# A change to a kernel

A Trainium2 kernel in raw Bass. Each change is traced through the code before it is run; then its result is given, and at the end why.

## The inputs

From the reference program:

~~~python
D_MODEL = 1024
BATCH = 1
SEQ = 1024
DEPTH = 1
DEC_BATCH = 8
DEC_SEQ = 8
PAST_LEN = 2048
PAGE_SIZE = 128
HEAD_DIM = 64
N_ATT_HEADS = 12
ATT_WIDTH = N_ATT_HEADS * HEAD_DIM
CONV_WIDTH = D_MODEL - ATT_WIDTH
MIX_WIDTH = ATT_WIDTH + CONV_WIDTH
CONV_K = 31
DILATED_BRANCHES = ((128, 1), (512, 4), (2048, 16))
MAX_WINDOW = 2048
N_BUCKETS = 32
MAX_EXACT = N_BUCKETS // 2
MAX_DISTANCE = 2048
N_MEM = 256
X_HEADS = 4
X_HEAD_DIM = D_MODEL // X_HEADS
D_FF = -(-(8 * D_MODEL) // (3 * 256)) * 256
EPS = 1e-6
ATT_SCALE = HEAD_DIM ** -0.5
X_SCALE = X_HEAD_DIM ** -0.5
kernel_name = 'hybrid_dilated_conformer_decoder_step'
_drawn_inputs = setup_inputs
def setup_inputs(seed: int = 0) -> dict:
    key = jax.random.key(seed)
    ks = jax.random.split(key, 32)
    f32 = jnp.float32
    buf_len = min(MAX_WINDOW, PAST_LEN)
    def nrm(k, shape, scale=1.0):
        return jax.random.normal(k, shape, f32) * scale
    def gain(k, shape):
        return 1.0 + 0.05 * jax.random.normal(k, shape, f32)
    return {
        'x_prompt': nrm(ks[0], (BATCH, SEQ, D_MODEL)),
        'x_sample': nrm(ks[1], (DEC_BATCH, DEC_SEQ, D_MODEL)),
        'mem_prompt': nrm(ks[2], (BATCH, N_MEM, D_MODEL)),
        'cache_win_k': nrm(ks[3], (DEPTH, DEC_BATCH, buf_len, N_ATT_HEADS, HEAD_DIM)),
        'cache_win_v': nrm(ks[4], (DEPTH, DEC_BATCH, buf_len, N_ATT_HEADS, HEAD_DIM)),
        'cache_conv': nrm(ks[5], (DEPTH, DEC_BATCH, CONV_K - 1, CONV_WIDTH), 0.5),
        'cache_mem_k': nrm(ks[6], (DEPTH, DEC_BATCH, N_MEM, X_HEADS, X_HEAD_DIM)),
        'cache_mem_v': nrm(ks[7], (DEPTH, DEC_BATCH, N_MEM, X_HEADS, X_HEAD_DIM)),
        'rpb_table': nrm(ks[8], (N_BUCKETS, N_ATT_HEADS), 0.5),
        'norm_mix_g': gain(ks[9], (DEPTH, D_MODEL)),
        'w_in': nrm(ks[10], (DEPTH, D_MODEL, 3 * ATT_WIDTH + 2 * CONV_WIDTH), D_MODEL ** -0.5),
        'conv_w': nrm(ks[11], (DEPTH, CONV_K, CONV_WIDTH), CONV_K ** -0.5),
        'conv_b': nrm(ks[12], (DEPTH, CONV_WIDTH), 0.02),
        'conv_ln_g': gain(ks[13], (DEPTH, CONV_WIDTH)),
        'conv_ln_b': nrm(ks[14], (DEPTH, CONV_WIDTH), 0.02),
        'w_out': nrm(ks[15], (DEPTH, MIX_WIDTH, D_MODEL), MIX_WIDTH ** -0.5),
        'norm_x_g': gain(ks[16], (DEPTH, D_MODEL)),
        'norm_mem_g': gain(ks[17], (DEPTH, D_MODEL)),
        'w_xq': nrm(ks[18], (DEPTH, D_MODEL, X_HEADS * X_HEAD_DIM), D_MODEL ** -0.5),
        'w_xk': nrm(ks[19], (DEPTH, D_MODEL, X_HEADS * X_HEAD_DIM), D_MODEL ** -0.5),
        'w_xv': nrm(ks[20], (DEPTH, D_MODEL, X_HEADS * X_HEAD_DIM), D_MODEL ** -0.5),
        'w_xo': nrm(ks[21], (DEPTH, X_HEADS * X_HEAD_DIM, D_MODEL), (X_HEADS * X_HEAD_DIM) ** -0.5),
        'norm_ffn_g': gain(ks[22], (DEPTH, D_MODEL)),
        'w_ffn_gate': nrm(ks[23], (DEPTH, D_MODEL, D_FF), D_MODEL ** -0.5),
        'w_ffn_up': nrm(ks[24], (DEPTH, D_MODEL, D_FF), D_MODEL ** -0.5),
        'w_ffn_down': nrm(ks[25], (DEPTH, D_FF, D_MODEL), D_FF ** -0.5),
        'norm_final_g': gain(ks[26], (D_MODEL,)),
    }
def setup_inputs(seed=0):
    import zlib
    import numpy as np
    out = dict(_drawn_inputs(seed))
    spreads = {}
    factors = {'conv_b': 4.631, 'conv_ln_g': 2.787, 'conv_ln_b': 8.0, 'norm_x_g': 8.0}
    for name, (base, spread) in spreads.items():
        noise = np.random.default_rng([zlib.crc32(name.encode()), seed]).standard_normal(out[name].shape)
        drawn = base * np.exp(spread * noise) if base else spread * noise
        out[name] = __import__('jax').numpy.asarray(drawn.astype(out[name].dtype))
    for name, factor in factors.items():
        out[name] = (out[name] * factor).astype(out[name].dtype)
    return out
~~~

## The kernel

This version passes the check below. Parts that the changes do not touch are left out, as marked.

~~~python
import math
from contextlib import ExitStack
import numpy as np
import concourse.bass as bass
from concourse import mybir
F32 = mybir.dt.float32
F32R = mybir.dt.float32r
ALU = mybir.AluOpType
ACT = mybir.ActivationFunctionType
AX = mybir.AxisListType
P = 128
D = 1024
KC = D // P
TP = 1024
NB, NI = 8, 8
TS = NB * NI
# ... lines 17 to 21 left out
HD, NH = 64, 12
AW = HD * NH
CW = D - AW
PAIRS = NH // 2
TAPS, HIST = 31, 30
BUF = 2048
# ... lines 28 to 35 left out
GL = ZERO + BUF + 16
STRIP = TP + 8
FAR, NEAR = 6, 4
KT = FAR + NEAR
NEAR0 = BUF - NEAR * P
FFT = FC // 2
def bucket_starts():
    def bucket(n):
        return n if n < 16 else min(31, 16 + int(math.log(n / 16) / math.log(128) * 16))
    return [next(n for n in range(BUF + 1) if bucket(n) >= b) for b in range(32)] + [BUF + 8]
# ... lines 46 to 50 left out
def layer_step(nc, A):
    ctx = ExitStack()
    with ctx:
        def sem(name):
            return ctx.enter_context(nc.semaphore(name))
# ... lines 56 to 68 left out
        q_blk = sb("q_blk", [P, PAIRS, NB, 32])
        ks_nat = sb("ks_nat", [TS, AW])
        vs_nat = sb("vs_nat", [P, AW])
        q_T = [xT[:, c, 0:TP] for c in range(PAIRS)]
        y_conv = xT[:, PAIRS:KC, :]
# ... lines 74 to 89 left out
        f_tab = sb("f_tab", [NH, BUF + 8], where=s0)
# ... lines 91 to 96 left out
        k_T = [sb(f"k_T{c}", [P, T], where=s_kv) for c in range(PAIRS)]
        v_nat = [sb(f"v_nat{c}", [P, QT, P], where=s_kv) for c in range(PAIRS)]
# ... lines 99 to 102 left out
        u_s = sb("u_s", [P, 2, NB, HIST + NI + 1], where=s1)
# ... lines 104 to 114 left out
        vn = sb("vn", [P, 4, KT, P], where=s2)
        srow = sb("srow", [P, KT * P + TS], where=s2)
        d_row = sb("d_row", [P, KT * P], where=s2)
        d_new = sb("d_new", [P, 2, TS], where=s2)
        pT_s = sb("pT_s", [P, KT + 1, P], where=s2)
# ... lines 120 to 130 left out
        d_strip = sb("d_strip", [P, BUF + NI], where=s2)
# ... lines 132 to 182 left out
        tools_f = norm_tools(s4, "f")
        act_hi = sb("act_hi", [P, 2, T], F32R, s4)
        act_lo = sb("act_lo", [P, 2, T], F32R, s4)
        gated = sb("gated", [P, 2, T], where=s4)
        f_th = sb("f_th", [P, T], where=s4)
        f_in = sb("f_in", [P, T], where=s4)
        factor = tools_f["tmp"][0]
        s4.close()
        s3.close()
        s5 = ExitStack()
        y_nat = [sb(f"y_nat{i}", [P, D], where=s5) for i in range(QT + 1)]
        s5.close()
        N_OUT = FIRST_QKV + 3 * PAIRS
        N_MEM = N_OUT + KC
        N_XQ = N_MEM + 2 * KC
        N_XO = N_XQ + KC
        N_FFN = N_XO + KC
        N_SLICES = N_FFN + 6 * FFT
        w_loaded = [sem(f"w_loaded{i}") for i in range(2)]
        w_ready = [sem(f"w_ready{i}") for i in range(2)]
        w_hi_done = sem("w_hi_done")
        w_used = [sem(f"w_used{i}") for i in range(2)]
        vec_loaded = sem("vec_loaded")
        vec_turned = sem("vec_turned")
        tab_loaded = sem("tab_loaded")
        tab_step = sem("tab_step")
        tab_stored = sem("tab_stored")
        gmix_loaded = sem("gmix_loaded")
        x_in = [sem(f"x_in{t}") for t in range(QT + 1)]
        x_loaded = [sem(f"x_loaded{i}") for i in range(3)]
        x_scaled = sem("x_scaled")
        x_rms = sem("x_rms")
        x_turned = sem("x_turned")
        hi_done = sem("hi_done")
        lo_done = sem("lo_done")
        tick = sem("tick")
        pool_step = sem("pool_step")
        s1a_over = sem("s1a_over")
        glu_ready = sem("glu_ready")
        a_done = sem("a_done")
        t_done = sem("t_done")
        dve_step = sem("dve_step")
        u_done = sem("u_done")
        cc_loaded = sem("cc_loaded")
        un_done = sem("un_done")
        qkv_ready = sem("qkv_ready")
        qkv_done = sem("qkv_done")
        kv_turned = sem("kv_turned")
        kv_done = sem("kv_done")
        v_out = sem("v_out")
        k_out = sem("k_out")
        conv_done = sem("conv_done")
        stored = sem("stored")
        ln_sums = sem("ln_sums")
        ln_act = sem("ln_act")
        ln_step = sem("ln_step")
# ... lines 239 to 244 stand in the diff
        sc_free = sem("sc_free")
        nm_ready = sem("nm_ready")
        ex_done = sem("ex_done")
        rr_done = sem("rr_done")
        t_full = [sem(f"t_full{i}") for i in range(3)]
        t_free = [sem(f"t_free{i}") for i in range(3)]
        st_ready = sem("st_ready")
        sr_done = sem("sr_done")
        snm_done = sem("snm_done")
        sx_done = sem("sx_done")
        srr_done = sem("srr_done")
        xr_turned = sem("xr_turned")
        xr_done = [sem(f"xr_done{i}") for i in range(2)]
        r_ready = sem("r_ready")
        r_added = sem("r_added")
        r_squared = sem("r_squared")
        r_summed = sem("r_summed")
        n_sum = sem("n_sum")
        n_rms = sem("n_rms")
        n_rinv = sem("n_rinv")
        n_diag = sem("n_diag")
        n_bc = sem("n_bc")
        n_tmp = sem("n_tmp")
        n_hi = sem("n_hi")
        n_lo = sem("n_lo")
        m_in = sem("m_in")
        m_step = sem("m_step")
        m_turned = sem("m_turned")
        m_hi_done = sem("m_hi_done")
        m_lo_done = sem("m_lo_done")
        m_read = sem("m_read")
        mw_hi = sem("mw_hi")
        m_kv_turned = sem("m_kv_turned")
        m_kv_done = sem("m_kv_done")
        mk_out = sem("mk_out")
        xq_ready = sem("xq_ready")
        xq_done = sem("xq_done")
        xs_ready = sem("xs_ready")
        xmx_done = sem("xmx_done")
        xe_done = sem("xe_done")
        xn_done = sem("xn_done")
        xt_turned = sem("xt_turned")
        xt_done = sem("xt_done")
        xv_ready = sem("xv_ready")
        xv_hi = sem("xv_hi")
        xv_lo = sem("xv_lo")
        c_in = [sem(f"c_in{i}") for i in range(4)]
        cq_ready = sem("cq_ready")
        ct_turned = [sem(f"ct_turned{i}") for i in range(2)]
        ct_done = [sem(f"ct_done{i}") for i in range(2)]
        cs_ready = sem("cs_ready")
        c_act = sem("c_act")
        c_dve = sem("c_dve")
        c_turned = sem("c_turned")
        co_ready = sem("co_ready")
        co_done = [sem(f"co_done{i}") for i in range(2)]
# ... lines 301 to 303 left out
        def own_head(h):
            return bank[h // 2][:, 256 * (h % 2):256 * (h % 2) + 256]\
                .rearrange("p (c b r) -> p c b r", c=2, b=4)[:, :, :, NI * h:NI * h + NI]
# ... lines 307 to 320 left out
        def proj_products(slot, rhs_hi, rhs_lo, groups, banks, chunks=KC):
            out = []
            for g, (t0, n) in enumerate(groups):
# ... lines 324 to 337 left out
        QKV = range(FIRST_QKV, FIRST_QKV + 3 * PAIRS)
# ... lines 339 to 349 left out
        STEPS, UNITS = 4 * PAIRS, 2 * PAIRS
# ... lines 351 to 391 left out
        def _(sp_):
# ... lines 393 to 428 left out
            sp_.dma_start(A["out_conv_s"][:, 0:HIST - NI, :], A["cache_conv3"][:, NI:HIST, :])\
# ... lines 430 to 442 left out
            sp_.dma_start(A["out_conv_s"][:, HIST - NI:HIST, :], us_nat[:, :]).then_inc(stored, 16)
# ... lines 444 to 451 left out
            third = (BUF - NI) // 3
            def keep_rows(b, of_values, part):
                src, dst = kept[of_values]
                row0 = b * BUF + part * third
                sp_.dma_start(dst[bass.ds(row0, third), :], src[bass.ds(row0 + NI, third), :]).then_inc(stored, 16)
            def store_v(c):
                sp_.wait_ge(kv_done, 6 * c + 6)
                sp_.dma_start(A["out_pv"].rearrange("(t p) c -> p t c", p=P)[:, :, c * P:(c + 1) * P],
                              v_nat[c][:, :, :]).then_inc(v_out, 16)
            def store_k(c):
                sp_.wait_ge(kv_done, 6 * c + 3)
# ... lines 463 to 465 left out
            for n in range(FIRST_QKV + 3, FIRST_QKV + 3 * PAIRS):
# ... lines 467 to 479 left out
            def load_sample_strip(c):
                for b in range(4):
                    for hh in range(2):
                        row = 32 * b + NI * hh
                        sp_.dma_start(d_strip[row:row + NI, :],
                                      bass.AP(tensor=A["g_scratch"].tensor, offset=(2 * c + hh) * GL + ZERO - 7,
                                              ap=[[1, NI], [1, BUF + NI]])).then_inc(d_loaded, 16)
            def load_far(rows, into, u, f0, f1, arrived):
                c, e = divmod(u, 2)
                cols = slice(c * P, (c + 1) * P)
                for b in range(4):
                    row0 = (4 * e + b) * BUF
                    groups = rows[row0:row0 + NEAR0, cols].rearrange("(g r) c -> g r c", r=16)
                    sp_.dma_start(into[0:96, b, 0:f1 - f0, :], groups[:, f0:f1, :]).then_inc(arrived, 16)
                groups = rows[4 * e * BUF:(4 * e + 4) * BUF, cols].rearrange("(b g r) c -> g b r c", b=4, r=16)
                for f in range(f0, f1):
                    g0 = 32 * (f // 2)
                    sp_.dma_start(into[96:P, :, f - f0, :], groups[g0:g0 + 32, :, 6 + f % 2, :]).then_inc(arrived, 16)
            def near_tiles(src, row0, t0, t1, c):
                return src[row0 + NEAR0 + t0 * P:row0 + NEAR0 + t1 * P, c * P:(c + 1) * P]\
                    .rearrange("(t p) c -> p t c", p=P)
            def load_keys(u, j):
                c, e = divmod(u, 2)
                buf, arrived = kb[(3 * u + j) % 2], kn_in[(3 * u + j) % 2]
                if j < 2:
                    load_far(ck_rows, buf, u, 4 * j, 4 + 2 * j, arrived)
                if j:
                    for b in range(4):
                        at, t0 = (2, 0) if j == 1 else (0, 2)
                        sp_.dma_start(buf[:, b, at:at + 2, :], near_tiles(ck_rows, (4 * e + b) * BUF, t0, t0 + 2, c))\
                           .then_inc(arrived, 16)
            def load_values(u):
                c, e = divmod(u, 2)
                load_far(cv_rows, vn, u, 0, FAR, vn_in)
                for b in range(4):
                    row0 = (4 * e + b) * BUF
                    sp_.dma_start(vn[:, b, FAR:KT, :], near_tiles(cv_rows, row0, 0, NEAR, c)).then_inc(vn_in, 16)
            def keys_turned(u, j):
                f = FILL[f"K{j}", u, 1 if j == 2 else 3]
                sp_.wait_ge(t_full[f % 3], f // 3 + 1)
            store_v(4)
            sp_.wait_ge(ln_step, 22)
            load_strips(0)
            sp_.wait_ge(d_made, 1)
            load_sample_strip(0)
            store_k(5)
            sp_.wait_ge(k_out, 96)
            load_keys(0, 0)
            sp_.wait_ge(kv_turned, 36)
            load_keys(0, 1)
            slot, use = weight_turn(N_OUT - 1)
            sp_.wait_ge(w_used[slot], use)
            load_values(0)
            store_v(5)
            for b in range(NB):
                sp_.dma_start(A["out_sk"][b, BUF - NI:BUF, :], ks_nat[b * NI:(b + 1) * NI, :]).then_inc(stored, 16)
                sp_.dma_start(A["out_sv"][b, BUF - NI:BUF, :], vs_nat[b * NI:(b + 1) * NI, :]).then_inc(stored, 16)
            for u in range(UNITS):
                keys_turned(u, 0)
                load_keys(u, 2)
                if u < UNITS - 1:
                    keys_turned(u, 1)
# ... lines 542 to 547 stand in the diff
                    if u % 2:
                        sp_.wait_ge(sc_free, 12 * (u + 1))
                        load_strips(u // 2 + 1)
                if u:
                    f = FILL["OS", u - 1, 0]
                    sp_.wait_ge(t_full[f % 3], f // 3 + 1)
                    load_values(u)
            for b in range(3):
                sp_.wait_ge(t_free[b], FILLS[b])
            sp_.dma_start(tools_x["tmp"][1][:, 0:D], A["norm_mem_g"].partition_broadcast(P)).then_inc(m_in, 16)
            for t in range(QT + 1):
                if t >= 6:
                    sp_.wait_ge(xr_turned, 2 * (t - 5))
                rows, src = (P, x_p[t * P:(t + 1) * P, :]) if t < QT else (TS, x_s)
                sp_.dma_start(xr_slot[t % 6][0:rows, :], src).then_inc(x_loaded[t // 3], 16)
            for t in range(2):
                sp_.wait_ge(xr_turned, 2 * (t + 7))
                sp_.dma_start(mn[:, t, :], A["mem_prompt"][t * P:(t + 1) * P, :]).then_inc(m_in, 16)
            def load_w_at(n, i, per, src):
                slot, use = weight_turn(n, i, per)
                hold(w_ready[slot], use - 1)
                sp_.dma_start(w_raw[slot][:, :].rearrange("p (k c) -> p k c", c=P), src)\
                   .then_inc(w_loaded[slot], 16)
            with sp_.Fori(1, KC // 2) as i:
                for c in range(2):
                    load_w_at(N_OUT + c, i, 2, A["w_out"][:, bass.ds((2 * i + c) * P, P)]
                              .rearrange("(k p) c -> p k c", p=P))
            def load_mem_w(i):
                for c, name in enumerate(("w_xk", "w_xv")):
                    load_w_at(N_MEM + c, i, 2, A[name][:, bass.ts(i, P)].rearrange("(k p) c -> p k c", p=P))
            for c, name in enumerate(("w_xk", "w_xv")):
                load_w(N_MEM + c, w_cols(A[name], 0))
            with sp_.Fori(1, KC) as i:
                load_mem_w(i)
            with sp_.Fori(0, KC // 2) as i:
                for c in range(2):
                    load_w_at(N_XQ + c, i, 2, A["w_xq"][:, bass.ds((2 * i + c) * P, P)]
                              .rearrange("(k p) c -> p k c", p=P))
            sp_.wait_ge(m_kv_done, 2 * KC + 2)
            sp_.dma_start(A["out_mv"].rearrange("(t p) c -> p t c", p=P), mv_nat[:, :, :]).then_inc(stored, 16)
            for c in range(2):
                load_w(N_XO + c, w_cols(A["w_xo"], c * P))
            for n in range(2 * NB):
                name, b = (("cache_mem_k", n) if n < NB else ("cache_mem_v", n - NB))
                if n < 4:
                    sp_.wait_ge(xs_ready, QT * (n + 1))
                elif n < NB + 4:
                    sp_.wait_ge(ct_turned[1], 2 * (n - 3))
                else:
                    sp_.wait_ge(co_ready, 2 * (n - NB - 3))
                sp_.dma_start(c_kv[n % 4][:, :, :], A[name][b, :, :].rearrange("(t p) c -> p t c", p=P))\
                   .then_inc(c_in[n % 4], 16)
            with sp_.Fori(1, KC // 2) as i:
                for c in range(2):
                    load_w_at(N_XO + c, i, 2, A["w_xo"][:, bass.ds((2 * i + c) * P, P)]
                              .rearrange("(k p) c -> p k c", p=P))
# ... lines 604 to 609 left out
                                  .rearrange("(k p) c -> p k c", p=P))
                        if batch is not None and k < 3:
                            keep_rows(batch, of_values, k)
            def load_down(n, i):
                for k in range(2):
                    if i is None:
                        src = A["w_ffn_down"][(FC - 2) * P:FC * P, k * 512:(k + 1) * 512]
                        slot, use = weight_turn(n + k)
                        sp_.wait_ge(w_ready[slot], use - 1)
                    else:
                        src = A["w_ffn_down"][bass.ds(i * (2 * P), 2 * P), k * 512:(k + 1) * 512]
                        slot, use = weight_turn(n + k, i, 6)
                        hold(w_ready[slot], use - 1)
                    sp_.dma_start(w_raw[slot][:, :].rearrange("p (k c) -> p k c", c=512),
                                  src.rearrange("(k p) c -> p k c", p=P)).then_inc(w_loaded[slot], 16)
            load_gate_up(N_FFN, None)
            with sp_.Fori(0, NB // 2) as i:
                for e in range(2):
                    load_gate_up(N_FFN + 4, 2 * i + e, i + NB // 2, e)
                    load_down(N_FFN + 8, 2 * i + e)
            with sp_.Fori(NB, FFT - 1) as i:
                load_gate_up(N_FFN + 4, i)
                load_down(N_FFN + 8, i)
            load_down(N_FFN + 6 * FFT - 2, None)
            for t in range(QT + 1):
                sp_.wait_ge(y_done[0], t + 1)
                sp_.wait_ge(y_done[1], t + 1)
                rows, dst = (P, A["out_yp"][t * P:(t + 1) * P, :]) if t < QT else (TS, A["out_ys"])
                sp_.dma_start(dst, y_nat[t][0:rows, :]).then_inc(stored, 16)
            sp_.wait_ge(mk_out, 16 * KC)
            sp_.wait_ge(v_out, 96)
            sp_.wait_ge(k_out, 96)
            sp_.wait_ge(stored, 16 * (3 + 2 * NB + 1 + 6 * NB + QT + 1))
        @block.gpsimd
        def _(pool):
            pool.memset(ident[:, :], 0.0).then_inc(pool_step, 1)
            pool.memset(ones[:, :], 1.0).then_inc(pool_step, 1)
            pool.memset(eps[:, :], EPS).then_inc(pool_step, 1)
            pool.memset(vec_nat[:, :], 0.0).then_inc(pool_step, 1)
            pool.wait_ge(pool_step, 1)
            pool.affine_select(out=ident[:, :], in_=ident[:, :], compare_op=ALU.not_equal, fill=1.0, base=0,
                               pattern=[[-1, P]], channel_multiplier=1).then_inc(pool_step, 1)
            pool.memset(q_blk[:, :, :, :], 0.0).then_inc(pool_step, 1)
            def split(slot, use, first=False, behind=0):
                pool.wait_ge(w_loaded[slot], 16 * use)
                if not first:
                    pool.wait_ge(w_used[slot], use - 1)
                    pool.sem_inc(tick, 1)
                pool.tensor_copy(w_hi[slot][:, :], w_raw[slot][:, :]).then_inc(w_hi_done, 1)
                pool.wait_ge(w_hi_done, 2 * use + (slot - 1 - behind))
                pool.tensor_tensor(w_lo[slot][:, :], w_raw[slot][:, :], w_hi[slot][:, :].bitcast(F32),
                                   ALU.subtract).then_inc(w_ready[slot], 1)
            for slot in range(2):
                split(slot, 1, True)
            with pool.Fori(2, N_OUT // 2 + 1) as use:
                for slot in range(2):
# ... lines 666 to 671 stand in the diff
            with pool.Fori(N_MEM // 2 + 1, N_XQ // 2 + 1) as use:
                for slot in range(2):
                    pool.wait_ge(mw_hi, 2 * use + (slot - 1 - N_MEM))
                    pool.tensor_tensor(w_lo[slot][:, :], w_raw[slot][:, :], w_hi[slot][:, :].bitcast(F32),
                                       ALU.subtract).then_inc(w_ready[slot], 1)
            with pool.Fori(N_XQ // 2 + 1, N_SLICES // 2 + 1) as use:
                for slot in range(2):
                    split(slot, use, behind=2 * KC)
        @block.tensor
        def _(pe):
            pe.wait_ge(pool_step, 5)
            def turn_x(t):
                rows = P if t < QT else TS
                pe.wait_ge(x_scaled, 2 * t + 2)
                for j in range(2):
                    if t >= 2:
                        pe.wait_ge(lo_done, 2 * (t - 2) + j + 1)
                    for i in range(4):
                        k = 4 * j + i
                        last = pe.transpose(bank[4 + 2 * (t % 2) + j][:, i * P:i * P + rows],
                                            x_nat[t][0:rows, k * P:(k + 1) * P], ident[0:rows, 0:rows])
                    last.then_inc(x_turned, 1)
            for t in range(3):
                turn_x(t)
            for e, (n, g) in enumerate(GLU):
                slot, use = weight_turn(n)
                pe.wait_ge(w_ready[slot], use)
                if n < 2:
                    t0, w = GROUPS[g]
                    pe.wait_ge(lo_done, 2 * ((t0 + w - 1) // P + 1))
                if e >= 4:
                    pe.wait_ge(*glu_out(e - 4))
                products = proj_products(slot, h_hi, h_lo, GROUPS[g:g + 1], bank[e % 4:e % 4 + 1])
                for third in range(3):
                    for _, out, w, r, start, stop in products[8 * third:8 * third + 8]:
                        last = pe.matmul(out, w, r, start=start, stop=stop)
                    if third == 2:
                        last.then_inc(*((glu_ready, 1) if g < 2 else (w_used[slot], 1)))
                    if (e, third) in TURN_AFTER:
                        turn_x(TURN_AFTER[e, third])
                if e == 3:
                    pe.wait_ge(vec_loaded, 16 * 7)
                    pe.wait_ge(lo_done, 2 * QT)
                    for c in range(2):
                        pe.transpose(bank[7][:, 64 * c:64 * c + 35], vec_nat[:, c * P:(c + 1) * P], ident[0:35, 0:35])
                    pe.transpose(bank[7][:, 128:152], gain_nat[:, :], ident[0:24, 0:24]).then_inc(vec_turned, 1)
                    pe.wait_ge(cc_loaded, 32)
                    for k in range(2):
                        for c in range(2):
                            last = pe.transpose(bank[6][:, 120 * (2 * k + c):120 * (2 * k + c) + 120],
                                                cc_nat[:, k, c * P:(c + 1) * P], ident[0:120, 0:120])
                    last.then_inc(vec_turned, 1)
            def turn_kv(c, which, j):
                r = 6 * c + 3 * which + j
                src, (t0, t1) = (v_T if which else k_T[c]), TURNS[j]
                out = bank[6 + r % 2]
# ... lines 728 to 730 left out
                else:
                    pe.wait_ge(kv_done, r - 1)
# ... lines 733 to 745 left out
            for n in QKV:
# ... lines 747 to 749 left out
                for g, out, w, r, start, stop in proj_products(slot, h_hi, h_lo, GROUPS, banks):
# ... lines 751 to 771 left out
                    if n == SUM_TILE and g < 2:
                        if g == 0:
                            pe.wait_ge(kv_done, 2 * (n - FIRST_QKV))
# ... lines 775 to 780 left out
                    if n == SQ_TILE and g < 2:
                        if g == 0:
                            pe.wait_ge(kv_done, 2 * (n - FIRST_QKV))
# ... lines 784 to 808 left out
            def sample_scores(u, j):
                c, e = divmod(u, 2)
                emptied(f"K{j}", u, 2 if j == 2 else 4)
                if 3 * u + j:
                    pe.wait_ge(sr_done, 3 * u + j)
                else:
                    pe.wait_ge(kv_done, 36)
# ... lines 816 to 859 left out
            def turn_sample_p(u):
                pe.wait_ge(sx_done, u + 1)
                for i, (t0, t1) in enumerate(NEW_TILES):
                    out, full = fill("PS", u, i)
                    for t in range(t0, t1):
                        n = P if t < KT else TS
                        last = pe.transpose(out[0:n, (t - t0) * P:(t - t0 + 1) * P], srow[:, t * P:t * P + n], ident[:, :])
                    last.then_inc(full, 1)
            def sample_values(u):
# ... lines 869 to 872 left out
                for t in range(KT + 1):
                    for b in range(4):
                        keys = vn[:, b, t, :] if t < KT else vs_nat[:, c * P:(c + 1) * P]
                        last = pe.matmul(out[32 * b:32 * b + 32, 0:P], pT_s[:, t, 32 * b:32 * b + 32], keys,
                                         start=t == 0, stop=t == KT)
# ... lines 878 to 882 left out
            pe.wait_ge(qkv_done, 9 * PAIRS)
            pe.wait_ge(kv_done, 6 * PAIRS)
# ... lines 885 to 923 left out
            def project_stream(n0, turns, step, rhs, banks, groups, free, ready, free_per, base=0):
                prods = [proj_products(s, *rhs, groups, banks[s]) for s in range(2)]
                ng = len(groups)
# ... lines 927 to 1148 left out
        def _(act):
# ... lines 1150 to 1182 left out
            def read_kv(c, which, j):
# ... lines 1184 to 1196 left out
                last.then_inc(kv_done, 1)
# ... lines 1198 to 1240 left out
            def turned_sample_p(u):
                for i, (t0, t1) in enumerate(NEW_TILES):
                    src, free = filled("PS", u, i)
                    full = min(t1, KT)
                    last = act.activation(pT_s[:, t0:full, :], src[:, 0:(full - t0) * P]
                                          .rearrange("p (t n) -> p t n", n=P), ACT.Copy)
                    if t1 > KT:
                        last = act.activation(pT_s[0:TS, KT, :], src[0:TS, (KT - t0) * P:(KT - t0 + 1) * P], ACT.Copy)
# ... lines 1249 to 1431 left out
        def _(dve):
# ... lines 1433 to 1437 left out
            dve.memset(u_p[:, :, :], 0.0).then_inc(dve_step, 1)
            dve.memset(u_s[:, :, :, :], 0.0).then_inc(dve_step, 1)
# ... lines 1440 to 1460 left out
            dve.tensor_copy(conv_vec[:, :, :], bank[7][:, 0:128].rearrange("p (c j) -> p c j", c=2)[:, :, 0:35])\
               .then_inc(dve_step, 1)
            dve.tensor_copy(gains[:, :], bank[7][:, 128:152]).then_inc(dve_step, 1)
            dve.wait_ge(dve_step, 4)
            dve.wait_ge(vec_turned, 2)
            dve.wait_ge(dve_step, 2)
# ... lines 1467 to 1471 left out
            last.then_inc(dve_step, 1)
# ... lines 1473 to 1500 left out
            for c in range(2):
                dve.tensor_copy(u_s[:, c, :, HIST:HIST + NI], u_new[:, c, :].rearrange("p (b i) -> p b i", b=NB))\
                   .then_inc(dve_step, 1)
            dve.wait_ge(dve_step, 7)
# ... lines 1505 to 1507 left out
            def read_qkv(n, g):
# ... lines 1509 to 1526 left out
                else:
                    dve.tensor_scalar(q_T[c][:, t0:TP], src[:, 0:LAST_P], HD ** -0.5, None, ALU.mult)
                    for hh in range(2):
                        half = slice(HD * hh, HD * hh + HD)
                        last = dve.tensor_scalar(q_blk[half, c, :, NI * hh:NI * hh + NI],
# ... lines 1532 to 1534 left out
            def conv_tap(unit):
                tap, c = CONV_UNITS[unit]
                w = conv_vec[:, c, tap:tap + 1]
                for part in range(2):
# ... lines 1539 to 1542 left out
                    else:
                        y = y_conv[:, c, TP:T].rearrange("p (b i) -> p b i", b=NB)
                        u = u_s[:, c, :, tap:tap + NI]
                    dve.scalar_tensor_tensor(out=y, in0=u, scalar=w, in1=y, op0=ALU.mult, op1=ALU.add)\
                       .then_inc(conv_done, 1)
            def centre(g):
                t0, n = GROUPS[g]
                dve.wait_ge(ln_sums, g + 1)
                for c in range(2):
                    dve.scalar_tensor_tensor(out=y_conv[:, c, t0:t0 + n], in0=bank[6 + g % 2][:, 0:n], scalar=-1.0 / CW,
                                             in1=y_conv[:, c, t0:t0 + n], op0=ALU.mult, op1=ALU.add)\
                       .then_inc(ln_step, 1)
            def spread(g):
                t0, n = GROUPS[g]
                dve.wait_ge(ln_act, 2 + g + 1)
                dve.reciprocal(ln_sd[:, t0:t0 + n], ln_sd[:, t0:t0 + n]).then_inc(ln_step, 1)
            def scale_rows():
                dve.wait_ge(ln_step, 10)
                for c in range(2):
                    for t0, n in GROUPS:
                        dve.tensor_tensor(y_conv[:, c, t0:t0 + n], y_conv[:, c, t0:t0 + n], ln_sd[:, t0:t0 + n],
                                          ALU.mult).then_inc(ln_step, 1)
            def swish(c):
                for g, (t0, n) in enumerate(GROUPS):
                    dve.wait_ge(ln_act, 5 + 2 * (3 * c + g) + 2)
                    dve.scalar_tensor_tensor(out=y_conv[:, c, t0:t0 + n], in0=ln_th[c][:, t0:t0 + n], scalar=1.0,
                                             in1=ln_sq[:, c, t0:t0 + n], op0=ALU.add, op1=ALU.mult)\
                       .then_inc(ln_step, 1)
            dve.wait_ge(pool_step, 6)
            dve.memset(vs_nat[:, :], 0.0).then_inc(dve_step, 1)
            for n in QKV:
                for g in range(3):
                    read_qkv(n, g)
                    for unit in conv_units(n, g):
                        conv_tap(unit)
                    if n == SUM_TILE - 1 and g == 2:
                        for c in range(2):
                            last = dve.tensor_scalar(half_vec[:, c, :], conv_vec[:, c, 33:35], 0.5, None, ALU.mult)
                        dve.wait_ge(conv_done, 2 + 2 * len(CONV_UNITS))
                        last.then_inc(ln_step, 1)
                    if n == SUM_TILE:
                        if g == 0:
                            centre(0)
                            centre(1)
                        elif g == 1:
                            centre(2)
                    if n == SQ_TILE:
                        if g == 1:
                            spread(0)
                            spread(1)
                        elif g == 2:
                            spread(2)
                            scale_rows()
                    if n == SQ_TILE + 1 and g < 2:
                        swish(g)
                    elif n == SQ_TILE + 1:
                        dve.wait_ge(ln_step, 22)
                        dve.memset(d_strip[:, :], 0.0).then_inc(d_made, 1)
            dve.memset(d_new[:, :, :], MASKED)
            dve.memset(pT_s[TS:P, KT, :], 0.0).then_inc(dve_step, 1)
            def filled(kind, at, i=0):
# ... lines 1604 to 1628 stand in the diff
                    dst = kt2[:, 2 * i:2 * i + 2, :].rearrange("p b n -> p (b n)") if j == 2 else kt01[:, i, :]
                    dve.tensor_copy(dst, src[:, :]).then_inc(free, 1)
            def bias_scores(d):
                if d % 4 == 0:
                    dve.wait_ge(strip_loaded, 32 * (d // 4 + 1))
                for m, (h, s, at, n, key0, qb, of) in enumerate(chunks(d)):
                    dve.wait_ge(sc_ready, 6 * d + m + 1)
                    first = P * (qb + 1) - key0
                    dve.tensor_tensor_reduce(out=sp[:, h, at:at + n], in0=bank[of][:, 0:n],
                                             in1=strip[h][:, first:first - n:-1], scale=1.0, scalar=LOWEST,
                                             op0=ALU.add, op1=ALU.max, accum_out=smax[:, h, s:s + 1]).then_inc(sc_free, 1)
                    if m < 2:
                        dve.wait_ge(sc_free, 6 * d + m + 1)
                        dve.tensor_scalar(nmax[:, h, 0:1], smax[:, h, 0:1], -1.0, None, ALU.mult).then_inc(nm_ready, 1)
                    elif m >= 4:
                        dve.wait_ge(sc_free, 6 * d + m + 1)
                        dve.tensor_scalar(nmax[:, h, 1:2], smax[:, h, 1:2], smax[:, h, 2:3], -1.0, ALU.max, ALU.mult)\
                           .then_inc(nm_ready, 1)
            def inverse_sums(d, s):
                if d:
                    f = FILL["P", d - 1, 4]
                    dve.wait_ge(t_full[f % 3], f // 3 + 1)
                for h in range(2):
                    dve.wait_ge(ex_done, 4 * d + 2 * s + h + 1)
                    dve.reciprocal(rrec[:, s, HD * h:HD * h + HD], rsum[:, h, s:s + 1].to_broadcast([P, HD]))\
                       .then_inc(rr_done, 1)
            def bias_sample(u, j):
# ... lines 1656 to 1661 stand in the diff
                if j == 2:
                    last = dve.tensor_tensor_reduce(out=srow[:, KT * P:], in0=bank[7][:, 256:256 + TS],
                                                    in1=d_new[:, e, :], scale=1.0, scalar=LOWEST,
                                                    op0=ALU.add, op1=ALU.max, accum_out=smx[:, 3:4])
                last.then_inc(sr_done, 1)
                if j == 2:
                    dve.wait_ge(sr_done, 3 * u + 3)
                    dve.tensor_reduce(smx[:, 4:5], smx[:, 0:4], AX.X, ALU.max).then_inc(snm_done, 1)
                    dve.wait_ge(snm_done, 2 * u + 1)
                    dve.tensor_scalar(snm[:, :], smx[:, 4:5], -1.0, None, ALU.mult).then_inc(snm_done, 1)
            def inverse_sample_sum(u):
                dve.wait_ge(sx_done, u + 1)
                dve.reciprocal(srr[:, :], srs[:, :]).then_inc(srr_done, 1)
            def read_values(d):
                c, a = divmod(d, 4)
                src, free = filled("O", d)
                for s, qb in enumerate((a, 7 - a)):
                    last = dve.tensor_tensor(xT[:, c, qb * P:(qb + 1) * P], src[:, s * P:(s + 1) * P],
                                             p_T[:, (18 + s) * P:(19 + s) * P], ALU.mult)
                last.then_inc(free, 1)
            def scale_sample(u):
                src, free = filled("OS", u)
                dve.wait_ge(srr_done, u + 1)
                dve.tensor_scalar(o_sb[:, :], src[:, 0:P], srr[:, 0:1], None, ALU.mult).then_inc(free, 1)
            def read_sample(u):
                c, e = divmod(u, 2)
                src, free = filled("OT", u)
                for hh in range(2):
                    half = slice(HD * hh, HD * hh + HD)
                    last = dve.tensor_copy(xT[half, c, TP + 32 * e:TP + 32 * e + 32].rearrange("p (b i) -> p b i", b=4),
                                           src[half, 0:P].rearrange("p (b r) -> p b r", b=4)
                                           [:, :, NI * hh:NI * hh + NI])
                last.then_inc(free, 1)
# ... lines 1695 to 1714 stand in the diff
                    read_sample(u - 1)
            inverse_sample_sum(UNITS - 1)
            read_values(STEPS - 1)
            scale_sample(UNITS - 1)
            read_sample(UNITS - 1)
            for b in range(3):
                dve.wait_ge(t_free[b], FILLS[b])
            dve.wait_ge(ln_step, 22)
            for k in range(KC):
                dve.wait_ge(n_hi, k + 1)
                dve.tensor_tensor(g_lo[:, k, :], xT[:, k, :], g_hi[:, k, :].bitcast(F32), ALU.subtract)\
                   .then_inc(n_lo, 1)
            dve.wait_ge(n_lo, KC)
            for t in range(QT + 1):
                n = P if t < QT else TS
                dve.wait_ge(xr_turned, 2 * t + 2)
                dve.tensor_copy(xT[:, 4:8, t * P:t * P + n],
                                bank[4 + 2 * (t % 2)][:, :].rearrange("p (k n) -> p k n", k=4)[:, :, 0:n])\
                   .then_inc(xr_done[1], 1)
            def add_residual(n0, tools, turn):
                dve.memset(tools["acc"][:, :], 0.0).then_inc(r_summed, 1)
                dve.sem_inc(r_added, 6)
                with dve.Fori(0, KC // 2) as i:
                    for s in range(2):
                        slot, use = weight_turn(n0 + s, i, 2)
                        for g, (t0, n) in enumerate(GROUPS):
                            if g < 2:
                                dve.wait_ge(r_ready, 4 * i + (16 * turn + 2 * s + g + 1))
                            else:
                                dve.wait_ge(w_used[slot], use)
                            place = xT[:, 2 * i + s, t0:t0 + n]
                            dve.tensor_tensor(place, bank[3 * s + g][:, 0:n], place, ALU.add)\
                               .then_inc(r_added, 1)
                        dve.wait_ge(r_squared, 2 * i + (KC * turn + s + 1))
                        dve.wait_ge(r_summed, 2 * i + ((KC + 1) * turn + s + 1))
                        dve.tensor_tensor(tools["acc"][:, :], tools["acc"][:, :], tools["sq"][s][:, :], ALU.add)\
                           .then_inc(r_summed, 1)
            def inverse_roots(tools, turn):
                dve.wait_ge(n_rms, 2 * turn + 2)
                for a, z, n in ((0, QT, P), (QT, QT + 1, TS)):
                    dve.reciprocal(tools["rinv"][0:n, a:z], tools["rms"][0:n, a:z]).then_inc(n_rinv, 1)
                dve.wait_ge(n_rinv, 2 * turn + 2)
            def diagonals(tools, turn):
                for t in range(QT + 1):
                    n = P if t < QT else TS
                    dve.tensor_scalar(tools["diag"][0:n, t, 0:n], ident[0:n, 0:n], tools["rinv"][0:n, t:t + 1], None,
                                      ALU.mult).then_inc(n_diag, 1)
            def norm_chunk(tools, turn, k):
                if k == 0:
                    dve.wait_ge(n_bc, 3 * turn + 3)
                if k >= 2 and turn < 2:
                    dve.wait_ge(n_lo, KC * (turn + 1) + k - 1)
                for g, (t0, n) in enumerate(TOKEN_BANKS):
                    x = xT[:, k, t0:t0 + n]
                    dve.scalar_tensor_tensor(out=x if turn == 2 else tools["tmp"][k % 2][:, t0:t0 + n], in0=x,
                                             scalar=gains[:, KC * turn + k:KC * turn + k + 1],
# ... lines 1771 to 1849 left out
            def pad_queries(b):
                if b >= 2:
                    dve.wait_ge(cs_ready, b - 1)
                for c in range(2):
                    last = dve.tensor_copy(cq_pad[b % 2][:, 32 * c:32 * c + 288].rearrange("p (h r) -> p h r", h=XH)
                                           [:, :, 0:NI],
                                           qx_s[:, :, b * NI:(b + 1) * NI].rearrange("p (h c) i -> p h c i", c=2)
# ... lines 1857 to 1984 left out
_OUTS = [('out_yp', (1, TP, D)), ('out_ys', (NB, NI, D)), ('out_pk', (1, 1, TP, NH, HD)),
         ('out_pv', (1, 1, TP, NH, HD)), ('out_conv_p', (1, 1, HIST, CW)), ('out_mk', (1, 1, NM, XH, XD)),
         ('out_mv', (1, 1, NM, XH, XD)), ('out_sk', (1, NB, BUF, NH, HD)), ('out_sv', (1, NB, BUF, NH, HD)),
# ... lines 1988 to 2017 left out
        views[name] = nc.dram_tensor(f"{name}_dram", shape, _mybir.dt.from_np(_np.dtype('float32')),
                                     kind="ExternalOutput").ap()
# ... lines 2020 to 2026 left out
~~~

## The check

Each version is built for the chip and then run in the instruction-level simulator with its race detector on. The run must end, and the outputs must be finite and agree with the reference within bounds. A version can fail by a data race, a semaphore race, a deadlock, NaN or inf, wrong values, a read of memory that it has not written, or a refusal by the build. The simulator fills memory that was never written with NaN and refuses most reads of bytes that still belong to an earlier tile. The race detector takes semaphore waits and drains, with what follows from them, as order. Queue order serves between TensorE's matmuls and transposes, except in the row-tile case below; on another engine it does not order a compute instruction's write after an earlier compute instruction's read, whatever the distance. It also counts as data races, when nothing orders them, two engines on one PSUM bank and 32-partition quadrant, reads included; two matmuls from different row tiles of one tiling mode into one bank and quadrant; and two Pool instructions in which different Q7 cores both read or both write the same 16 partitions, the cores being counted from each operand's start partition. A wait on an engine's compute instruction covers its earlier compute instructions. Most reads of SBUF or PSUM bytes last written under another tensor's name are refused, padding included.

## Change 1, to the kernel above

~~~diff
--- before.py
+++ after.py
@@ -239,6 +239,7 @@
         strip_loaded = sem("strip_loaded")
         d_loaded = sem("d_loaded")
         d_made = sem("d_made")
+        dn_made = sem("dn_made")
         kn_in = [sem(f"kn_in{i}") for i in range(2)]
         vn_in = sem("vn_in")
         sc_ready = sem("sc_ready")
@@ -542,6 +543,7 @@
                     load_keys(u + 1, 0)
                     if u % 2:
                         sp_.wait_ge(d_made, u // 2 + 2)
+                        sp_.wait_ge(dn_made, u // 2 + 1)
                         load_sample_strip(u // 2 + 1)
                     keys_turned(u, 2)
                     load_keys(u + 1, 1)
@@ -666,6 +668,19 @@
                     split(slot, use)
             for slot in range(2):
                 split(slot, N_OUT // 2 + 1)
+            def bias_rows(c):
+                pool.wait_ge(d_loaded, 128 * (c + 1))
+                if c:
+                    pool.wait_ge(sr_done, 6 * c)
+                far = d_row[:, 0:FAR * P].rearrange("p (f n) -> p f n", n=P)
+                groups = d_strip[:, BUF + NI - 1:BUF + NI - 1 - NEAR0:-1].rearrange("p (g r) -> p r g", r=16)
+                pool.tensor_copy(far[:, :, 0:96], groups[:, 0:FAR, :])
+                for q in range(3):
+                    pool.tensor_copy(far[:, 2 * q:2 * q + 2, 96:P], groups[:, 6:8, 32 * q:32 * q + 32])
+                pool.tensor_copy(d_row[:, FAR * P:KT * P], d_strip[:, 7 + NEAR * P:7:-1]).then_inc(d_made, 1)
+            pool.wait_ge(kv_done, 6 * PAIRS)
+            for c in range(PAIRS):
+                bias_rows(c)
             with pool.Fori(N_OUT // 2 + 2, N_MEM // 2 + 1) as use:
                 for slot in range(2):
                     split(slot, use)
@@ -1604,25 +1619,14 @@
                 f = FILL[kind, at, i]
                 dve.wait_ge(t_full[f % 3], f // 3 + 1)
                 return bank[4 + f % 3], t_free[f % 3]
-            def bias_rows(c):
+            def new_rows(c):
                 dve.wait_ge(d_loaded, 128 * (c + 1))
-                if c:
-                    dve.wait_ge(sr_done, 6 * c)
-                else:
-                    dve.wait_ge(dve_step, 9)
-                far = d_row[:, 0:FAR * P].rearrange("p (f n) -> p f n", n=P)
-                groups = d_strip[:, BUF + NI - 1:BUF + NI - 1 - NEAR0:-1].rearrange("p (g r) -> p r g", r=16)
-                dve.tensor_copy(far[:, :, 0:96], groups[:, 0:FAR, :])
-                for q in range(3):
-                    dve.tensor_copy(far[:, 2 * q:2 * q + 2, 96:P], groups[:, 6:8, 32 * q:32 * q + 32])
-                dve.tensor_copy(d_row[:, FAR * P:KT * P], d_strip[:, 7 + NEAR * P:7:-1])
                 for e in range(2):
                     for b in range(4):
                         rows = slice(32 * b, 32 * b + 32)
                         at = NI * (4 * e + b)
                         last = dve.tensor_copy(d_new[rows, e, at:at + NI], d_strip[rows, 7::-1])
-                last.then_inc(d_made, 1)
-                dve.wait_ge(d_made, c + 2)
+                last.then_inc(dn_made, 1)
             def turned_keys(u, j):
                 for i in range(2 if j == 2 else 4):
                     src, free = filled(f"K{j}", u, i)
@@ -1656,6 +1660,10 @@
                 e = u % 2
                 n = 256 if j == 2 else 512
                 dve.wait_ge(st_ready, 3 * u + j + 1)
+                if u % 2 == 0 and j == 0:
+                    dve.wait_ge(d_made, u // 2 + 2)
+                if u % 2 == 0 and j == 2:
+                    dve.wait_ge(dn_made, u // 2 + 1)
                 last = dve.tensor_tensor_reduce(out=srow[:, 512 * j:512 * j + n], in0=bank[7][:, 0:n],
                                                 in1=d_row[:, 512 * j:512 * j + n], scale=1.0, scalar=LOWEST,
                                                 op0=ALU.add, op1=ALU.max, accum_out=smx[:, j:j + 1])
@@ -1695,20 +1703,20 @@
             for d in range(STEPS):
                 u, second = divmod(d, 2)
                 if d % 4 == 0:
-                    bias_rows(d // 4)
+                    new_rows(d // 4)
                 turned_keys(u, 2 if second else 0)
                 if u and not second:
                     inverse_sample_sum(u - 1)
                 bias_scores(d)
-                inverse_sums(d, 0)
                 bias_sample(u, 1 if second else 0)
-                inverse_sums(d, 1)
                 if second:
                     if u:
                         scale_sample(u - 1)
                     bias_sample(u, 2)
                 else:
                     turned_keys(u, 1)
+                inverse_sums(d, 0)
+                inverse_sums(d, 1)
                 if d:
                     read_values(d - 1)
                 if second and u:
~~~

### Trace

1. Hunks in order.
   - Declarations: new semaphore `dn_made`.
   - SP unit loop: one more wait, `dn_made >= u // 2 + 1`, before `load_sample_strip(u // 2 + 1)` rewrites `d_strip`.
   - Pool: `bias_rows(c)` now builds `d_row` from `d_strip` here, for c = 0..5, after the two `N_OUT // 2 + 1` splits; increments `d_made`.
   - DVE: `bias_rows` becomes `new_rows`, keeping only the `d_new` copies and incrementing `dn_made`. The waits on `sr_done`, `dve_step` 9 and `d_made` c + 2 leave it.
   - DVE `bias_sample`: waits on `d_made` (even u, j = 0) and `dn_made` (even u, j = 2).
   - DVE step loop: both `inverse_sums` calls move behind `bias_sample` and `turned_keys(u, 1)`.

2. `dn_made` and `d_made` counts. `d_made` gets 1 from the DVE memset of `d_strip`, then one per Pool `bias_rows(c)`, so strip c is consumed at c + 2. `dn_made` reaches c + 1. SP at u = 1 waits 2 and 1, which means strip 0 was read by both engines. At u = 5 it waits 4 and 3 (strip 2). At u = 9, the last, it waits 6 and 5 (strip 4), then loads strip 5. Two engines increment `d_made`, but Pool's first increment follows `d_loaded >= 128`, which SP reaches only after `d_made >= 1`. The increments cannot be mistaken for each other.

3. First Pool access. Does Pool see the strip bytes? `load_sample_strip` issues 4 × 2 DMAs of 16, so 128 per strip, and `wait_ge(d_loaded, 128 * (c + 1))` is the full count of everything issued. That chain includes SP's `d_made >= 1`, hence the DVE memset and all earlier DVE work, the `ln_step` 22 wait among it. Older users of `d_row`'s bytes: the two splits before it wait `w_used` for the last QKV slices, and `kv_done >= 36` covers the ACT side. The full overlay map is left out; the old DVE gate offered no printed order beyond these.

4. `d_row` traffic. Pool's five copies write disjoint columns: 6 × 96, three pairs of 32 over two tiles, and 512 near columns, together 6 × 128 + 512 = 1280 = KT × P. All operands start at partition 0, so each Q7 core stays on its own partitions. All are SBUF operands, legal for Pool. Read after write: DVE waits `d_made >= u // 2 + 2` at u = 0, j = 0 (2), u = 2 (3), u = 10 (7). Odd u and j = 1, 2 follow on the same queue. Write after read: Pool waits `sr_done >= 6 * c`; unit 2c − 1, j = 2 brings `sr_done` to 3(2c − 1) + 3 = 6c. Both directions are ordered.

5. Does Pool now hold up weights? The next splits start at `N_OUT // 2 + 2`, whose loads SP issues after the whole units loop. Pool's waits need only SP strips and DVE `sr_done`, neither of which needs those splits. No cycle appears.

6. Moved `inverse_sums`. In step d it waits for `FILL["P", d - 1, 4]` and `ex_done`; PE's transposes of P(d − 1) therefore belong to step d, and P(d), which needs `rr_done` of d, to a later one. `turned_keys(u, 1)` in front of it waits only for K1 fills. The PE schedule is left out, so the rotation of the three banks cannot be traced exactly, but the printed `read_values(d - 1)` after it agrees with P(d − 1) being step d's work. Nothing printed closes a cycle.

7. Removed waits: `sr_done` for `d_new`. `new_rows(1)` overwrites columns that `bias_sample(1, 2)` read. On DVE, queue order does not order a write after an earlier read. But `bias_sample(1, 2)` runs `dve.wait_ge(sr_done, 3 * u + 3)` = 6 before its reduce, and the reading instruction carried that increment. For c = 5 the same wait at u = 9 gives 30. Closed by that line. Rewrites of round 0's copies by round 1 are covered by `dn_made >= 1` at u = 0, j = 2.

8. Removed wait: `dve_step` 9. What did it order? The increments printed are: `u_p` 1, `u_s` 2, `conv_vec` 3, `gains` 4, the `last` copy 5, two `u_s` copies 6 and 7, `vs_nat` 8, and `dve.memset(pT_s[TS:P, KT, :], 0.0).then_inc(dve_step, 1)` 9. Immediately before the ninth stands `dve.memset(d_new[:, :, :], MASKED)`, with no increment of its own. A wait on 9 therefore covered the `d_new` memset too.

9. Is another order left at c = 0? After the two memsets DVE enters d = 0 and `new_rows(0)`. Its only wait is `d_loaded >= 128`. That chain goes back to `d_made` 1, the `d_strip` memset, which is issued before the `d_new` memset, so it says nothing about that one. The first copy, `d_new[0:32, 0, 0:8]`, then overwrites bytes the memset writes; all eight copies do, for example `d_new[96:128, 1, 56:64]`. No other wait on DVE lies between.

10. Does the queue itself serve? The Trainium skill's VectorE page calls the drain between Vector instructions a start-to-start gap and not a data-visibility fence. The check grants queue order only to TensorE and otherwise takes semaphore waits and drains. If the memset's late writes landed after a copy, bias columns would become `MASKED`. The pair memset/copy on `d_new` is two writes that no semaphore orders, on every schedule.

11. `pT_s` memset: its consumers wait on later DVE increments such as `sr_done` or `snm_done`, which cover earlier DVE instructions. That part of the lost wait is harmless.

12. Weighing. The Pool move, `d_row`, `d_strip` and the counts are ordered. The remaining fault is the unordered write pair on `d_new` at c = 0, met before the first sample score. A possible bank-rotation stall is unsupported by printed lines. The forecast is a data race, with doubt only over how strictly two writes on one Vector queue are judged.

Verdict before the run: it fails with a data race (chance of passing: 24 in 100).

### Result

The version failed with a data race.

~~~text
RaceCondition: Single-core race (core 0)
WRITE(d_new) without proper synchronization with prior op WRITE(d_new) which is DVE instruction #296, but this WRITE is only synchronized with DVE instructions through #290.
Prior Instruction I-11584 : DVE Memset out=[dt.float32@d_new_set:[[128, 128], [1, 128]]] mode=Const constant=4048155338 
Current Instruction I-11587 : DVE TensorCopy wait:S[d_loaded]>=128 out=[dt.float32@d_new_set:[[128, 32], [1, 8]]] in=[dt.float32@d_strip_set+7:[[2056, 32], [-1, 8]]] 
~~~

## Trying a fix

Steps 8 and 9 found this: DVE instruction #296 is the `d_new` memset, I-11587 is a copy by `new_rows(0)`, and `d_loaded` >= 128 reaches only #290. A repair can restore the wait on `dve_step` 9 before those copies; only c = 0 needs it.

~~~diff
--- before.py
+++ after.py
@@ -1621,4 +1621,6 @@
                 return bank[4 + f % 3], t_free[f % 3]
             def new_rows(c):
+                if c == 0:
+                    dve.wait_ge(dve_step, 9)
                 dve.wait_ge(d_loaded, 128 * (c + 1))
                 for e in range(2):
~~~

The ninth `dve_step` increment sits on the `pT_s` memset, right behind the `d_new` memset, so waiting for it covers both before the first copy. The increment comes earlier on the same queue, so the wait cannot stall. What remains is a second fault in the left-out parts: older bytes under `d_row`, now first written by Pool, or the bank rotation around the moved `inverse_sums`. Neither shows in a printed line. Chance of passing: 82 in 100.

The patched version passed the check.

The run confirms that the restored wait ends the race and that, in the simulator, nothing behind it fails; the patched version was not run on a chip. It puts back the order that the check found missing. All that the change moved stays moved; the wait also holds the copies for the `pT_s` memset, which they do not need. An increment on the `d_new` memset itself, with a wait on it, would be narrower. The left-out overlay map and PE schedule named in the forecast were doubts about unseen lines.

## Why change 1 failed

The rule comes from the message and the check: under this check, a write over an earlier write on the Vector engine needs a semaphore wait or a drain, direct or through what follows from one, since the queue does not order the two. Before the change the c = 0 branch of the old `bias_rows` protected the copies, through a count that the increment-less memset stood in front of. The wait on the strip's load reaches back only to an older memset.

On a chip likely only the checker objects. By the skill's held-instruction model, which no vendor document describes, the `pT_s` memset starts at partition 64, another quadrant than `d_new`'s output, so it waits for the `d_new` memset to finish; the copy, back in quadrant 0, is held too. Chip not run.

The trace in hindsight. Steps 8 and 9 decided it, and they hold. Step 3's last clause is too wide: the old gate's wait on `dve_step` 9 also covered the DVE instructions issued after the `d_strip` memset, as step 8 finds. Step 5's "only" leaves out Pool's `pool.wait_ge(kv_done, 6 * PAIRS)`, which holds up nothing in the patched run. Step 10 left the chip at a conditional and did not apply the held-instruction model. Steps 3 and 6 rested on left-out lines, the overlay map and the PE schedule. The patched version passes with the Pool `bias_rows` and the moved `inverse_sums` unchanged, so in the simulator neither an overlay clash nor the stall doubted in step 6 appears. Step 7 is borne out: the patched `new_rows` has no `sr_done` wait for c above 0, and the run passes.

To carry over. When a block moves to another engine, list each wait it carried and ask which earlier reads and writes on the old engine that wait covered, with or without an increment of their own, especially an initial memset just before the counted instruction.
